# A change to a kernel

A Trainium2 kernel in Tile for eight cores. Each change is traced through the code before it is run; then its result is given, and at the end why.

## The inputs

From the reference program:

~~~python
D_MODEL = 1024
BATCH = 1
SEQ = 256
DEPTH = 1
CONV_DIM = 1024
CONV_K = 31
HG_HEADS = 8
HG_DK = 128
HG_DV = 128
HG_CHUNK = 64
HG_KDIM = HG_HEADS * HG_DK
HG_VDIM = HG_HEADS * HG_DV
OFF_CA = 0
OFF_CB = OFF_CA + CONV_DIM
OFF_Q = OFF_CB + CONV_DIM
OFF_F = OFF_Q + HG_KDIM
OFF_I = OFF_F + HG_KDIM
OFF_G = OFF_I + HG_VDIM
OFF_GC = OFF_G + HG_VDIM
OFF_GH = OFF_GC + D_MODEL
IN_COLS = OFF_GH + D_MODEL
N_EXPERTS = 32
TOP_K = 4
D_FF = 1024
SWIGLU_ALPHA = 1.702
SWIGLU_LIMIT = 7.0
MOE_BLOCK = 256
EPS = 1e-6
N_MOD = 6
kernel_name = "hybrid_conv_hgrn2_moe_adaln_block"
_drawn_inputs = setup_float32
def setup_float32(seed: int = 0) -> dict:
    key = jax.random.key(0)
    ks = jax.random.split(key, 24)
    n = jax.random.normal
    f32 = jnp.float32
    D, L = D_MODEL, DEPTH
    return {
        "x": n(ks[0], (BATCH, SEQ, D), f32),
        "c": n(ks[1], (BATCH, D), f32),
        "w_ada": n(ks[2], (L, D, N_MOD * D), f32) * (0.5 * D ** -0.5),
        "b_ada": n(ks[3], (L, N_MOD * D), f32) * 0.01,
        "g_mix": 1.0 + 0.02 * n(ks[4], (L, D), f32),
        "w_in": n(ks[5], (L, D, IN_COLS), f32) * D ** -0.5,
        "conv_dw": n(ks[6], (L, CONV_K, CONV_DIM), f32) * CONV_K ** -0.5,
        "conv_dw_bias": n(ks[7], (L, CONV_DIM), f32) * 0.01,
        "conv_ln_g": 1.0 + 0.02 * n(ks[8], (L, CONV_DIM), f32),
        "conv_ln_b": n(ks[9], (L, CONV_DIM), f32) * 0.01,
        "w_conv_out": n(ks[10], (L, CONV_DIM, D), f32) * CONV_DIM ** -0.5,
        "lb_param": n(ks[11], (L + 1, HG_KDIM), f32) * 0.5,
        "hgrn_norm_g": 1.0 + 0.02 * n(ks[12], (L, HG_DV), f32),
        "w_hgrn_out": n(ks[13], (L, HG_VDIM, D), f32) * HG_VDIM ** -0.5,
        "w_out": n(ks[14], (L, D, D), f32) * D ** -0.5,
        "g_ffn": 1.0 + 0.02 * n(ks[15], (L, D), f32),
        "w_router": n(ks[16], (L, D, N_EXPERTS), f32) * D ** -0.5,
        "b_router": n(ks[17], (L, N_EXPERTS), f32) * 0.01,
        "w1": n(ks[18], (L, N_EXPERTS, D, 2 * D_FF), f32) * D ** -0.5,
        "b1": n(ks[19], (L, N_EXPERTS, 2 * D_FF), f32) * 0.01,
        "w2": n(ks[20], (L, N_EXPERTS, D_FF, D), f32) * D_FF ** -0.5,
        "b2": n(ks[21], (L, N_EXPERTS, D), f32) * 0.01,
        "g_final": 1.0 + 0.02 * n(ks[22], (D,), f32),
    }
def setup_float32(seed=0):
    import zlib
    import numpy as np
    out = dict(_drawn_inputs(seed))
    spreads = {}
    factors = {'b_ada': 3.66,
     'g_mix': 6.29,
     'conv_dw_bias': 64.0,
     'conv_ln_g': 64.0,
     'conv_ln_b': 200.0,
     'hgrn_norm_g': 8.0,
     'g_ffn': 14.17,
     'b_router': 42.226,
     'b1': 55.27,
     'b2': 200.0,
     'g_final': 22.481}
    for name, (base, spread) in spreads.items():
        noise = np.random.default_rng([zlib.crc32(name.encode()), seed]).standard_normal(out[name].shape)
        drawn = base * np.exp(spread * noise) if base else spread * noise
        out[name] = __import__('jax').numpy.asarray(drawn.astype(out[name].dtype))
    for name, factor in factors.items():
        out[name] = (out[name] * factor).astype(out[name].dtype)
    return out
def setup_inputs():
    return {k: jnp.asarray(v).astype(jnp.bfloat16) for k, v in setup_float32(0).items()}
~~~

## The kernel

This version passes the check below. Parts that the changes do not touch are left out, as marked.

~~~python
import contextlib
import concourse.bass as bass
from concourse import mybir
BF = mybir.dt.bfloat16
F32 = mybir.dt.float32
ALU = mybir.AluOpType
ACTF = mybir.ActivationFunctionType
AX = mybir.AxisListType
RG = [list(range(8))]
ALL = ("core_a", "core_b", "hbm")
CAP = 128
NSLOT = 11
ENG = mybir.EngineType
def input_shard_spec():
    col3 = (None, None, ALL)
    col2 = (None, ALL)
    return {
        "conv_dw": col3, "conv_dw_bias": col2, "conv_ln_g": col2, "conv_ln_b": col2,
        "w_conv_out": col3, "lb_param": col2, "w_hgrn_out": col3, "w_out": col3,
        "w1": (None, ALL, None, None), "b1": (None, ALL, None),
        "w2": (None, ALL, None, None),
    }
def kernel(tc, ins, outs):
    nc = tc.nc
    V, S, G, T = nc.vector, nc.scalar, nc.gpsimd, nc.tensor
    chain = []
    gates = {}
    def bulk(out, in_, depth=4):
        d = nc.sync.dma_start(out=out, in_=in_)
        if len(chain) >= depth:
            tc.add_manual_dep(
                d.ins, chain[-depth].ins.name,
                mybir.DependencyInfo(mybir.DependencyClass.Sync, mybir.DependencyReason.DATA),
                reason="bulk pacing")
        g = gates.get(len(chain) - gates.get("base", 0))
        if g is not None:
            tc.add_manual_dep(
                d.ins, g.ins.name,
                mybir.DependencyInfo(mybir.DependencyClass.Sync, mybir.DependencyReason.DATA),
                reason="exchange first")
        chain.append(d)
        return d
    PERSIST = {"gf", "ident", "identf", "ones_b", "eps", "iota", "wr", "b1t", "b2t", "mod2", "A2",
               "ltri", "vt", "modl2", "ones_f", "pay", "sq", "x1r", "x1q", "ones_k", "whl", "wrs", "lc", "wz", "ga2r", "b1c", "m2s", "brz", "gfr", "sel4"}
    ALIAS = {"mTa": "x_sb", "oTa": "wadaA", "gg": "junkV"}
    with tc.sbuf_pool(name="sb", bufs=1) as sb, tc.sbuf_pool(name="wp", bufs=NSLOT) as wp, \
            tc.psum_pool(name="psU", bufs=2) as psU:
        cur = [contextlib.ExitStack()]
        early = cur[0].enter_context(tc.sbuf_pool(name="early", bufs=1))
        where = [early]
        def st(shape, dt, name):
            if name in PERSIST:
                return sb.tile(shape, dt, name=name, tag=name)
            n = 1
            for d in shape[1:]:
                n *= d
            if dt == F32 and n == 256 and shape[0] == 128 and where[0] is early:
                return early.tile(shape, dt, name=name, tag="t1k", bufs=20)
            return where[0].tile(shape, dt, name=name, tag=ALIAS.get(name, name))
        def mm(o, lhsT, rhs, start=True, stop=True):
            T.matmul(o, lhsT, rhs, start=start, stop=stop)
        x_sb = st([128, 2, 1024], BF, "x_sb")
        vrA = st([128, 128], BF, "vrA")
        S.dma_start(out=vrA[0:8, :], in_=ins["c"][0].rearrange("(k p) -> k p", p=128))
        vrB = st([128, 128], BF, "vrB")
        vrC = st([128, 128], BF, "vrC")
        vrD = st([128, 128], BF, "vrD")
        bulk(x_sb[:, 0], ins["x"][0, 0:128, :])
        S.dma_start(out=x_sb[:, 1], in_=ins["x"][0, 128:256, :])
        pid = nc.partition_id()
        b_ada_v = ins["b_ada"][0].rearrange("(k p) -> k p", p=128)
        wadaA = st([128, 8, 256], BF, "wadaA")
        wada_v = ins["w_ada"][0].rearrange("(k p) n -> p k n", p=128)
        bulk(wadaA[:], wada_v[:, :, bass.ds(pid * 256, 256)])
        nc.sync.dma_start(out=vrC[0:2, :], in_=b_ada_v[bass.ds(pid * 2, 2), :])
        win = st([128, 8, 8, 128], BF, "win")
        w_in_v = ins["w_in"][0].rearrange("(k p) (j c) -> j p k c", p=128, j=8)
        PA, PB, PQ, PF, PI, PG, PGC, PGH = range(8)
        def load_win(js):
            for j in js:
                for h in range(2):
                    bulk(win[:, j, h * 4:h * 4 + 4], w_in_v[j][:, h * 4:h * 4 + 4, bass.ds(pid * 128, 128)])
        load_win((PB,))
        load_win((PA, PF))
        nc.sync.dma_start(out=vrD[8:12, :], in_=b_ada_v[bass.ds(pid * 4 + 16, 4), :])
        load_win((PQ,))
        wadaB = st([128, 8, 512], BF, "wadaB")
        for h in range(4):
            bulk(wadaB[:, h * 2:h * 2 + 2], wada_v[:, h * 2:h * 2 + 2, bass.ds(pid * 512 + 2048, 512)])
        load_win((PG, PI, PGH, PGC))
        wco = st([128, 8, 128], BF, "wco")
        bulk(wco[:], ins["w_conv_out"][0].rearrange("(p k) n -> p k n", p=128))
        who = st([128, 8, 128], BF, "who")
        bulk(who[:], ins["w_hgrn_out"][0].rearrange("(p k) n -> p k n", p=128))
        wo = st([128, 8, 128], BF, "wo")
        bulk(wo[:], ins["w_out"][0].rearrange("(p k) n -> p k n", p=128))
        def load_expert(e):
            res = []
            if e == 0:
                gates["base"] = len(chain)
            dp = 4 if e == 0 else 6
            for q in range(4):
                t = wp.tile([128, 4096], BF, name=f"w1_{e}_{q}", tag="w")
                tv = t[:].rearrange("p (g k n) -> p g k n", g=2, k=8)
                for g in range(2):
                    for k0, k1 in ((0, 4), (4, 8)):
                        cut = (k0, k0 + 2, k1) if e == 0 and (q, g, k0) in ((1, 0, 4), (2, 1, 4)) else (k0, k1)
                        for ka, kb in zip(cut, cut[1:]):
                            bulk(tv[:, g, ka:kb],
                                 ins["w1"][0, e].rearrange("(k p) (g q n) -> g q p k n", p=128, g=2, q=4)[g, q][:, ka:kb], dp)
                res.append(tv)
            for q in range(2):
                t = wp.tile([128, 4096], BF, name=f"w2_{e}_{q}", tag="w")
                if e == 3:
                    tv = t[:].rearrange("p (f n) -> p f n", f=8)
                    for h in range(2):
                        for f0, f1 in ((0, 4), (4, 8)) if not (q and h) else ((0, 4), (4, 6), (6, 8)):
                            bulk(tv[:, f0:f1, h * 256:(h + 1) * 256],
                                 ins["w2"][0, e, f0 * 128:f1 * 128, q * 512 + h * 256:q * 512 + (h + 1) * 256]
                                 .rearrange("(f p) n -> p f n", p=128), dp)
                    res.append(tv)
                    continue
                tv = t[:].rearrange("p (f n) -> p f n", f=4)
                for h in range(4):
                    bulk(tv[:, h], ins["w2"][0, e, q * 512 + h * 128: q * 512 + (h + 1) * 128, :], dp)
                res.append(tv)
            return res
        man = contextlib.ExitStack()
        man.enter_context(tc.manual_schedule(engines={ENG.PE, ENG.Activation, ENG.DVE, ENG.SP}))
        man_pool = contextlib.ExitStack()
        man_pool.enter_context(tc.manual_schedule(engines={ENG.Pool}))
        S.preload_act_table_set("natural_log_exp_and_others")
        S.dma_start(out=vrB[0:31, :], in_=ins["conv_dw"][0])
        S.dma_start(out=vrB[31:32, :], in_=ins["conv_dw_bias"][:, :])
        S.dma_start(out=vrB[34:42, :], in_=ins["g_mix"][0].rearrange("(k p) -> k p", p=128))
        warms = []
        wz = st([128, 512], BF, "wz")
        V.memset(wz[:], 0.0)
        ident = st([128, 128], BF, "ident")
        identf = st([128, 128], F32, "identf")
        ones_f = st([128, 128], F32, "ones_f")
        ones_b = st([128, 128], BF, "ones_b")
        ones_k = st([128, 1], BF, "ones_k")
        eps = st([128, 1], F32, "eps")
        mask = st([128, 128], F32, "mask")
        ltri = st([128, 128], BF, "ltri")
        iota = st([128, CAP], BF, "iota")
        Kt = st([128, 2, 8, 8, 16], BF, "Kt")
        G.memset(ones_f[:], 1.0)
        G.affine_select(out=identf[:], in_=ones_f[:], pattern=[[1, 128]], compare_op=ALU.is_equal,
                        fill=0.0, base=0, channel_multiplier=-1)
        G.dma_start(out=vrB[32:34, :], in_=ins["lb_param"][:, :])
        V.tensor_copy(ident[:], identf[:])
        sta = st([128, 8, 4], F32, "sta")
        V.memset(sta[:, 0, 0:1], 0.0)
        mod2 = st([128, 8, 4], F32, "mod2")
        V.memset(mod2[:, 0, 0:1], 0.0)
        cTa = st([128, 8, 256], BF, "cTa")
        V.memset(cTa[:, 0, 0:1], 0.0)
        x1r = st([128, 8, 256], BF, "x1r")
        V.memset(x1r[:, 0, 0:1], 0.0)
        x1q = st([128, 8, 2], F32, "x1q")
        V.memset(x1q[:, 0, 0:1], 0.0)
        V.memset(eps[:], 1e-6)
        V.memset(ones_b[:], 1.0)
        V.memset(ones_k[:], 1.0 / 1024)
        b1t = st([16, 4, 128], BF, "b1t")
        b2t = st([32, 1024], BF, "b2t")
        brz = st([128, 32], BF, "brz")
        G.memset(brz[:], 0.0)
        G.affine_select(out=mask[:], in_=ones_f[:], pattern=[[1, 128]], compare_op=ALU.is_ge,
                        fill=0.0, base=0, channel_multiplier=-1)
        G.affine_select(out=ltri[:], in_=ones_f[:], pattern=[[1, 128]], compare_op=ALU.is_gt,
                        fill=0.0, base=0, channel_multiplier=-1)
        G.iota(iota[:], pattern=[[1, CAP]], base=-256, channel_multiplier=0, allow_small_or_imprecise_dtypes=True)
        man_pool.close()
        def sig_pre(src, shape, nm, op1=None, s2=None):
            xc = st(shape, F32, nm + "_xc")
            V.tensor_scalar(out=xc[:], in0=src, scalar1=-42.0, scalar2=None, op0=ALU.max)
            return xc
        def sig_post(out, xc):
            S.activation(xc[:], xc[:], ACTF.Exp, scale=-1.0)
            S.activation(xc[:], xc[:], ACTF.Ln, bias=1.0)
            S.activation(out, xc[:], ACTF.Exp, scale=-1.0)
        def rsqrt(out, src, scale=1.0):
            S.activation(out, src, ACTF.Ln, scale=scale, bias=eps[:])
            S.activation(out, out, ACTF.Exp, scale=-0.5)
        def allgather(dst, src, nm, pat="R p f -> S p R f"):
            with tc.collective(replica_groups=RG, shared_outs=[dst], sems=1, stream=nm) as cc:
                cc.remote_dma_broadcast_einops(dst, src, remote_sem=cc.sems[0], repeat=pat, sizes={"b": 8} if "b" in pat else None)
                cc.wait_inc(cc.sems[0], 16, acquire=[dst])
        PERM = "R (a b) f -> S (R a) b f"
        with tc.psum_pool(name="psA", bufs=6) as psA:
            def ps(shape, dt, name):
                if name in ("cv_ps", "ig_ps"):
                    return psU.tile(shape, dt, name=name, tag="u")
                return psA.tile(shape, dt, name=name, tag="a")
            def warm(n):
                w = ps([128, 512], F32, f"warm{len(warms)}")
                warms.append(w)
                for _ in range(n):
                    mm(w[:], wz[:, 0:128], wz[:])
            def proj(pst, j):
                for k in range(8):
                    mm(pst, win[:, j, k], hT[:, k], k == 0, k == 7)
            warm(5)
            vA_ps = ps([128, 8], BF, "vA_ps")
            T.transpose(vA_ps[:], vrA[0:8, :], ident[0:8, 0:8])
            warm(3)
            vtA = st([128, 8], F32, "vtA")
            V.tensor_copy(vtA[:], vA_ps[:])
            cT = vtA[:]
            ssx = st([128, 2], F32, "ssx")
            junk = st([128, 1024], BF, "junk")
            junkV = st([128, 1024], BF, "junkV")
            rsx = st([128, 2], F32, "rsx")
            csx = sig_pre(cT, [128, 8], "cs")
            S.activation(junk[:], x_sb[:, 0, :], ACTF.Square, accum_out=ssx[:, 0:1])
            V.scalar_tensor_tensor(out=junkV[:], in0=x_sb[:, 1, :], scalar=1.0, in1=x_sb[:, 1, :], op0=ALU.mult, op1=ALU.mult,
                                   accum_out=ssx[:, 1:2])
            csig = st([128, 8], F32, "csig")
            sig_post(csig[:], csx)
            rsqrt(rsx[:], ssx[:], 1.0 / 1024)
            chl = st([128, 8, 2], BF, "chl")
            cact = st([128, 8], F32, "cact")
            V.tensor_tensor(out=cact[:], in0=csig[:], in1=cT, op=ALU.mult)
            V.tensor_copy(chl[:, :, 0], cact[:])
            V.tensor_tensor(out=chl[:, :, 1], in0=cact[:], in1=chl[:, :, 0], op=ALU.subtract)
            dgx = st([128, 2, 2, 128], BF, "dgx")
            def dgx_lo(j):
                V.scalar_tensor_tensor(out=dgx[:, j, 1], in0=identf[:], scalar=rsx[:, j:j + 1], in1=dgx[:, j, 0],
                                       op0=ALU.mult, op1=ALU.subtract)
            for j in range(2):
                S.activation(dgx[:, j, 0], identf[:], ACTF.Copy, scale=rsx[:, j:j + 1])
            vC_ps = ps([128, 2], BF, "vC_ps")
            T.transpose(vC_ps[:], vrC[0:2, :], ident[0:2, 0:2])
            badaA = st([128, 2], F32, "badaA")
            V.tensor_copy(badaA[:], vC_ps[:])
            mdA_ps = ps([128, 2, 2], F32, "mdA_ps")
            for m in range(2):
                for k in range(8):
                    mm(mdA_ps[:, m, :], wadaA[:, k, m * 128:(m + 1) * 128], chl[:, k, :], k == 0, k == 7)
            dgx_lo(0)
            modlA = st([128, 2], F32, "modlA")
            V.tensor_tensor(out=modlA[:], in0=badaA[:], in1=mdA_ps[:, :, 0], op=ALU.add)
            V.tensor_tensor(out=modlA[:], in0=modlA[:], in1=mdA_ps[:, :, 1], op=ALU.add)
            mod1 = st([128, 8, 2], F32, "mod1")
            allgather(mod1[:], modlA[:], "mod")
            m1 = mod1[:].rearrange("p a b -> p (a b)")
            sh1, sc1 = m1[:, 0:8], m1[:, 8:16]
            dgx_lo(1)
            warm(1)
            vB_ps = ps([128, 42], BF, "vB_ps")
            T.transpose(vB_ps[:], vrB[0:42, :], ident[0:42, 0:42])
            vt = st([128, 42], F32, "vt")
            V.tensor_copy(vt[:], vB_ps[:])
            dw, dwb, gmix = vt[:, 0:31], vt[:, 31:32], vt[:, 34:42]
            xt = []
            for q in range(4):
                t = ps([128, 2, 256], F32, f"xt{q}")
                xt.append(t)
                for kk in range(2):
                    k = q * 2 + kk
                    for j in range(2):
                        for h in range(2):
                            mm(t[:, kk, j * 128:(j + 1) * 128], x_sb[:, j, k * 128:(k + 1) * 128], dgx[:, j, h], h == 0, h == 1)
            warm(1)
            dg = st([128, 31, 128], BF, "dg")
            def diag(eng, js):
                for j in js:
                    if eng is S:
                        S.activation(dg[:, j], ident[:], ACTF.Copy, scale=dw[:, j:j + 1])
                    else:
                        V.tensor_scalar(out=dg[:, j], in0=ident[:], scalar1=dw[:, j:j + 1], scalar2=None, op0=ALU.mult)
            diag(V, range(0, 4))
            diag(S, range(4, 8))
            A1 = st([128, 8], F32, "A1")
            a1 = V.scalar_tensor_tensor(out=A1[:], in0=sc1, scalar=1.0, in1=gmix, op0=ALU.add, op1=ALU.mult)
            def late_load(out, in_):
                after_a1(G.dma_start(out=out, in_=in_))
            def after_a1(d):
                tc.add_manual_dep(
                    d.ins, a1.ins.name,
                    mybir.DependencyInfo(mybir.DependencyClass.Sync, mybir.DependencyReason.DATA),
                    reason="after the first exchange")
            hT = st([128, 8, 256], BF, "hT")
            for k in range(8):
                if k // 2 % 2 == 0:
                    V.tensor_scalar(out=hT[:, k], in0=xt[k // 2][:, k % 2], scalar1=A1[:, k:k + 1], scalar2=sh1[:, k:k + 1],
                                    op0=ALU.mult, op1=ALU.add)
                else:
                    S.activation(hT[:, k], xt[k // 2][:, k % 2], ACTF.Identity, scale=A1[:, k:k + 1], bias=sh1[:, k:k + 1])
            late_load(out=vrD[0:8, :], in_=ins["g_ffn"][0].rearrange("(k p) -> k p", p=128))
            late_load(out=vrD[12:13, :], in_=ins["conv_ln_g"][:, :])
# ... lines 295 to 312 left out
            def projK(pst, j, ks):
                for n, k in enumerate(ks):
                    mm(pst, win[:, j, k], hT[:, k], n == 0, n == 7)
            KO = (0, 2, 1, 3, 4, 6, 5, 7)
# ... lines 317 to 328 left out
            S.activation(dl[:], dl[:], ACTF.Exp)
            S.activation(dl[:], dl[:], ACTF.Ln, bias=1.0)
            lb = st([128, 1], F32, "lb")
            S.activation(lb[:], dl[:, 1:2], ACTF.Exp, scale=-1.0)
# ... lines 333 to 345 left out
            L2 = st([128, 256], F32, "L2")
            S.activation(L1[:], Ez[:], ACTF.Ln, scale=lb[:], bias=1.0)
            S.activation(L2[:], Ez[:], ACTF.Ln, bias=1.0)
            diag(V, range(20, 27))
            diag(S, range(27, 31))
# ... lines 351 to 370 left out
            Kd = st([128, 2, 8, 16], BF, "Kd")
            S.activation(Kd[:].rearrange("p a b c -> p (a b c)"), kx[:], ACTF.Exp, scale=-1.0, bias=lomlb[:])
            R = st([128, 2, 8, 8], F32, "R")
            for tl in range(2):
# ... lines 375 to 386 left out
            SC = 128.0 ** -0.5
            Qt = st([128, 256], BF, "Qt")
            V.scalar_tensor_tensor(out=Qt[:], in0=q_ps[:], scalar=SC, in1=E1[:], op0=ALU.mult, op1=ALU.mult)
            def ktile(tl):
                for I in range(8):
                    V.tensor_tensor(out=Kt[:, tl, I, 0:I + 1], in0=Kd[:, tl, 0:I + 1],
                                    in1=Rb[:, tl, I, 0:I + 1].unsqueeze(2).to_broadcast([128, I + 1, 16]), op=ALU.mult)
            ktile(0)
            og_ps = ps([128, 2, 128], F32, "ig_ps")
            def igproj(t, pj):
                for j in range(2):
                    for k in range(8):
                        mm(t[:, j], hT[:, k, j * 128:(j + 1) * 128], win[:, pj, k], k == 0, k == 7)
# ... lines 400 to 408 left out
            ub16 = st([128, 2, 256], BF, "ub16")
            S.activation(ub16[:, 1], cv_ps[:], ACTF.Square, bias=dwb)
            S.activation(ub16[:, 0], cv_ps[:], ACTF.Identity, bias=dwb)
            st_ps = ps([128, 2, 2], F32, "st_ps")
            for j in range(2):
# ... lines 414 to 424 left out
            Eq = st([128, 128], F32, "Eq")
            S.activation(Eq[:], Gx[:, 129:257], ACTF.Exp, bias=nG[:, 0:1])
            Kf = st([128, 128], BF, "Kf")
            S.activation(Kf[:], k2[:], ACTF.Exp, scale=-1.0, bias=nG[:, 1:2])
            S.copy(ng[:], ng_ps[:])
            ktile(1)
# ... lines 431 to 450 left out
            S.copy(v_sb[:], iv_ps[:])
            S.activation(ogx[:], ogx[:], ACTF.Ln, bias=1.0)
            S.activation(sg[:], ogx[:], ACTF.Exp, scale=-1.0)
            at = st([128, 2, 128], BF, "at")
# ... lines 455 to 473 left out
            V.tensor_scalar(out=m2[:], in0=m2[:], scalar1=0.0, scalar2=None, op0=ALU.max)
            rsqrt(rsl[:, 0], m2[:])
            sso = st([128, 2], F32, "sso")
            S.activation(junk[:, 0:128], o_ps[:, 0], ACTF.Square, accum_out=sso[:, 0:1])
            S.activation(junk[:, 128:256], o_ps[:, 1], ACTF.Square, accum_out=sso[:, 1:2])
            rso = st([128, 2], F32, "rso")
            rsqrt(rso[:], sso[:], 1.0 / 128)
            V.tensor_tensor(out=sg[:], in0=sg[:], in1=og_ps[:], op=ALU.mult)
            V.tensor_tensor(out=rsl[:, 1], in0=lnv[:, :, 0], in1=rsl[:, 0], op=ALU.mult)
# ... lines 483 to 511 left out
            for h in hv:
                S.activation(us[:, h], us[:, h], ACTF.Exp, scale=-1.0, bias=lnc[:, 1:2])
            for h in hv:
                S.activation(us[:, h], us[:, h], ACTF.Ln, bias=1.0)
            for h in hv:
                S.activation(us[:, h], us[:, h], ACTF.Exp, scale=-1.0)
# ... lines 518 to 573 left out
            for h in range(2):
                for k in range(8):
                    mm(lc_ps[:], m2s[:, h, 8 + k:9 + k].to_broadcast([128, 128]), wr[:, k], h == 0 and k == 0, False)
            mm(lc_ps[:], ones_b[:], brz[:], False, True)
            lc = st([128, 32], F32, "lc")
            V.tensor_copy(lc[:], lc_ps[:])
            ga2r = st([128, 1024], F32, "ga2r")
            for q in range(2):
# ... lines 582 to 586 left out
                if q:
                    S.copy(ga2r[:, 512:1024], r_ps[:])
                else:
                    V.tensor_copy(ga2r[:, 0:512], r_ps[:])
            warm(4)
# ... lines 592 to 617 left out
            for j in range(2):
                for h in range(2):
                    for k in range(8):
                        mm(lg_ps[:, j], x1a[:, k, j * 128:(j + 1) * 128], whl[:, h, k],
                           h == 0 and k == 0, h == 1 and k == 7)
            rs2 = st([128, 2], F32, "rs2")
            V.tensor_reduce(out=rs2[:], in_=x1q[:].rearrange("p r j -> p j r"), axis=AX.X, op=ALU.add)
            rsqrt(rs2[:], rs2[:])
            lgt = st([128, 2, 32], F32, "lgt")
            top = st([128, 2, 8], F32, "top")
# ... lines 628 to 665 left out
            def onehot(e0, n):
                V.tensor_tensor(out=Pr[:, e0:e0 + n], in0=iota[:].unsqueeze(1).unsqueeze(1).to_broadcast([128, n, 2, CAP]),
                                in1=pos[:, :, e0:e0 + n].rearrange("p j e -> p e j").unsqueeze(3).to_broadcast([128, n, 2, CAP]),
                                op=ALU.is_equal)
# ... lines 670 to 674 left out
            def modulate(eng, k, dst, src):
                if eng is V:
                    V.tensor_scalar(out=dst, in0=src, scalar1=A2[:, k:k + 1], scalar2=sh2[:, k:k + 1], op0=ALU.mult, op1=ALU.add)
                else:
                    S.activation(dst, src, ACTF.Identity, scale=A2[:, k:k + 1], bias=sh2[:, k:k + 1])
            for h in range(2):
                g_ps = ps([128, 4, CAP], F32, f"g0_ps{h}")
# ... lines 682 to 685 left out
                for kk in range(4):
                    modulate(S if h == 0 else V, h * 4 + kk, xg[:, h * 4 + kk, 0:CAP], g_ps[:, kk])
            sel = st([128, 2, 32], BF, "sel")
            V.tensor_tensor(out=sel[:], in0=lgt[:], in1=top[:, :, 3:4].to_broadcast([128, 2, 32]), op=ALU.is_ge)
# ... lines 690 to 697 left out
            W = [None] * 4
            acts = [None] * 4
            def w1_mm(e, q):
                if e == 0 and q == 0:
                    for i in range(4):
                        W[i] = load_expert(i)
                if q == 0:
                    acts[e] = late.tile([128, 8, CAP], BF, name=f"act{e}", tag="act", bufs=2)
                u = psU.tile([128, 4, CAP], F32, name=f"u{e}_{q}", tag="u")
# ... lines 707 to 712 left out
            def w1_act(e, q, u):
                gl = late.tile([128, 2, CAP], F32, name=f"gl{e}_{q}", tag="gl", bufs=2)
                ln = late.tile([128, 2, CAP], F32, name=f"ln{e}_{q}", tag="lin", bufs=2)
# ... lines 716 to 718 left out
                sg_ = late.tile([128, 2, CAP], F32, name=f"sg{e}_{q}", tag="sgm", bufs=2)
# ... lines 720 to 725 left out
            def gather_rest(ks):
                for k in ks:
                    g_ps = ps([128, 3, CAP], F32, f"g_ps{k}")
                    for j in range(2):
                        mm(g_ps[:], x1t[:, j, k * 128:(k + 1) * 128], Pr[:, 1:4, j], j == 0, j == 1)
                    modulate(V if k in (0, 2, 6) else S, k, xg[:, k, CAP:], g_ps[:].rearrange("p e c -> p (e c)"))
            gather_rest(range(0, 4))
            u00 = w1_mm(0, 0)
# ... lines 734 to 737 left out
            V.tensor_scalar(out=flag[:], in0=fmax[:], scalar1=float(CAP), scalar2=None, op0=ALU.is_gt)
            S.preload_act_table_set("sigmoid_and_others")
            ws_ps = ps([CAP, 4, 2], F32, "ws_ps")
            for e in range(4):
# ... lines 742 to 751 left out
        def bias_weights():
            V.tensor_tensor(out=wall[:], in0=ex[:], in1=sume[:].unsqueeze(2).to_broadcast([128, 2, 32]), op=ALU.mult)
            V.tensor_copy(wahl[:, :, 0], wall[:])
            V.tensor_tensor(out=wahl[:, :, 1], in0=wall[:], in1=wahl[:, :, 0], op=ALU.subtract)
        def bias_rows(psY):
            w_ps = psY.tile([32, 2, 2, 128], BF, name="w_ps", tag="y0")
            for j in range(2):
                for h in range(2):
                    T.transpose(w_ps[:, j, h], wahl[:, j, h], ident[:])
            for j in range(2):
                V.tensor_copy(wT[:, :, :, j], w_ps[:, j, :, bass.ds(pid * 16, 16)])
        def own_rows():
            for j in range(2):
                V.tensor_copy(x1s[:, :, :, j], x1a[:, :, bass.ds(pid * 16 + j * 128, 16)])
        def final_constants(psY):
            gf_ps = psY.tile([128, 256], F32, name="gf_ps", tag="y0")
            mm(gf_ps[:], sel4[:], gfr[:])
            V.tensor_copy(gf[:], gf_ps[:])
            bx_ps = psY.tile([128, 256], BF, name="bx_ps", tag="y1")
            for k in range(8):
                c, kk = k // 2, k % 2
                T.transpose(bx_ps[c * 32:(c + 1) * 32, kk * 128:(kk + 1) * 128],
                            x1s[:, k].rearrange("p a j -> p (a j)"), ident[:])
            V.tensor_copy(bx[:], bx_ps[:])
            G.memset(grp[:], 0.0)
            for c in range(4):
                for d in range(4):
                    G.tensor_scalar(out=grp[c * 32:(c + 1) * 32, d * 32:(d + 1) * 32],
                                    in0=identf[c * 32:(c + 1) * 32, c * 32:(c + 1) * 32],
                                    scalar1=1.0 / 1024, scalar2=None, op0=ALU.mult)
            G.memset(selr[:], 0.0)
            rsel = st([128, 16], F32, "rsel")
            V.tensor_reduce(out=rsel[:], in_=identf[:].rearrange("p (r a) -> p a r", a=16), axis=AX.X, op=ALU.add)
            for j in range(2):
                V.tensor_copy(selr[:, j, :, j], rsel[:])
        w1_act(0, 0, u00)
        x1s = st([128, 8, 16, 2], BF, "x1s")
        bx = st([128, 256], BF, "bx")
        mo = [st([128, 2, n], BF, f"mo{i}") for i, n in enumerate((512, 256, 256))]
        with tc.psum_pool(name="psY", bufs=1) as psY:
            acc = [psY.tile([128, 2, 256], F32, name=f"acc{i}", tag=f"acc{i}") for i in range(4)]
            ys = [None] * 4
            def y_alloc(e):
                y = None
                if e < 3:
                    y = [psY.tile([CAP, 512], F32, name=f"y{e}_{c}", tag=f"y{c}") for c in range(2)]
                ys[e] = late.tile([CAP, 1024], BF, name=f"ysb{e}", tag="ysb", bufs=2)
                return y, ys[e]
            def y_stage(e, y, ysb):
                if e < 3:
                    for f in range(8):
                        for c in range(2):
                            mm(y[c][:], acts[e][:, f], W[e][4 + f // 4][:, f % 4, c * 512:(c + 1) * 512], f == 0, f == 7)
                    for c in range(2):
                        V.scalar_tensor_tensor(out=ysb[:, c * 512:(c + 1) * 512], in0=y[c][:], scalar=wsl[:, e:e + 1],
                                               in1=ga2r[0:CAP, c * 512:(c + 1) * 512], op0=ALU.mult, op1=ALU.mult)
                else:
                    yt = [[psY.tile([CAP, 256], F32, name=f"y3_0{h}", tag=f"y{h}") for h in range(2)],
                          [psU.tile([CAP, 256], F32, name=f"y3_1{h}", tag="u") for h in range(2)]]
                    def part(c, h, fs):
                        for f in fs:
                            mm(yt[c][h][:], acts[e][:, f], W[e][4 + c][:, f, h * 256:(h + 1) * 256], f == 0, f == 7)
                    def scale(c, h):
                        lo = c * 512 + h * 256
                        V.scalar_tensor_tensor(out=ysb[:, lo:lo + 256], in0=yt[c][h][:], scalar=wsl[:, e:e + 1],
                                               in1=ga2r[0:CAP, lo:lo + 256], op0=ALU.mult, op1=ALU.mult)
                    for h in range(2):
                        part(0, h, range(0, 6))
                    for h in range(2):
                        part(0, h, range(6, 8))
                    scale(0, 0)
                    scale(0, 1)
                    part(1, 0, range(0, 4))
                    comb(e, 0)
                    drain(0)
                    part(1, 0, range(4, 8))
                    scale(1, 0)
                    comb(e, 1)
                    drain(1)
                    part(1, 1, range(0, 8))
                    scale(1, 1)
                    comb(e, 2)
                    drain(2)
                    comb(e, 3)
                    drain(3)
            def comb(e, i):
                for j in range(2):
                    mm(acc[i][:, j], Cm[:, e, j * 128:(j + 1) * 128], ys[e][:, i * 256:(i + 1) * 256], e == 0 and j == 0, e == 3 and j == 1)
            def drain(i):
                t, lo = (mo[0], i * 256) if i < 2 else (mo[i - 1], 0)
                (V.tensor_copy if i == 1 else S.copy)(t[:, :, lo:lo + 256], acc[i][:])
            def overflow():
                N = 256 - CAP
                H = N // 2
                ovf = late.tile([128, 2, 1024], F32, name="ovf", tag="ovf")
                V.memset(ovf[:], 0.0)
                io = late.tile([128, N], BF, name="io", tag="io")
                G.iota(io[:], pattern=[[1, N]], base=CAP - 256, channel_multiplier=0, allow_small_or_imprecise_dtypes=True)
                w1v = ins["w1"][0].rearrange("e (k p) (g q n) -> e q g p k n", p=128, g=2, q=4)
                w2v = ins["w2"][0].rearrange("e (q f p) n -> e q p f n", p=128, q=4)
                b1v = b1c[:].rearrange("p e (g q j) -> p e q g j", g=2, q=4)
                with tc.For_i(0, 4, 1) as e, tc.For_i(0, 4, 1) as q:
                    t1 = late.tile([128, 2, 8, 256], BF, name="t1", tag="wov")
                    for g in range(2):
                        G.dma_start(out=t1[:, g], in_=w1v[bass.ds(e, 1), bass.ds(q, 1)][0, 0, g])
                    t2 = late.tile([128, 2, 1024], BF, name="t2", tag="wo2")
                    G.dma_start(out=t2[:], in_=w2v[bass.ds(e, 1), bass.ds(q, 1)][0, 0])
                    bq = late.tile([128, 2, 2], F32, name="bq", tag="bq")
                    V.tensor_copy(bq[:].unsqueeze(1).unsqueeze(1), b1v[:, bass.ds(e, 1), bass.ds(q, 1)])
                    pr = late.tile([128, 2, N], BF, name="pr", tag="pro")
                    V.tensor_tensor(out=pr[:], in0=io[:].unsqueeze(1).to_broadcast([128, 2, N]),
                                    in1=pos[:, :, bass.ds(e, 1)].to_broadcast([128, 2, N]), op=ALU.is_equal)
                    xv = late.tile([128, 8, N], BF, name="xv", tag="xv")
                    for k in range(8):
                        g_ps = psY.tile([128, N], F32, name=f"gv{k}", tag=f"y{k % 2}")
                        for j in range(2):
                            mm(g_ps[:], x1t[:, j, k * 128:(k + 1) * 128], pr[:, j], j == 0, j == 1)
                        modulate(V, k, xv[:, k], g_ps[:])
                    we = late.tile([128, 2, 2], BF, name="we", tag="we")
                    V.tensor_copy(we[:].unsqueeze(3), whl2[:, :, :, bass.ds(e, 1)])
                    w_ps = psY.tile([H, 2, 2], F32, name="wv_ps", tag="y0")
                    for h in range(2):
                        for j in range(2):
                            mm(w_ps[:, h], pr[:, j, h * H:(h + 1) * H], we[:, j], j == 0, j == 1)
                    wv = late.tile([H, 2], F32, name="wv", tag="wvs")
                    V.tensor_reduce(out=wv[:], in_=w_ps[:], axis=AX.X, op=ALU.add)
                    c_ps = psY.tile([H, 2, 256], BF, name="cv_ps2", tag="y1")
                    for h in range(2):
                        for j in range(2):
                            T.transpose(c_ps[:, h, j * 128:(j + 1) * 128], pr[:, j, h * H:(h + 1) * H], ident[:])
                    cv = late.tile([H, 2, 256], BF, name="cv", tag="cvs")
                    V.tensor_copy(cv[:], c_ps[:])
                    u = [psY.tile([128, 2, N], F32, name=f"uv{g}", tag=f"y{g}") for g in range(2)]
                    for g in range(2):
                        for jj in range(2):
                            for k in range(8):
                                mm(u[g][:, jj], t1[:, g, k, jj * 128:(jj + 1) * 128], xv[:, k], k == 0, k == 7)
                    gl = late.tile([128, 2, N], F32, name="glv", tag="glv")
                    ln = late.tile([128, 2, N], F32, name="lnv", tag="lnv")
                    for jj in range(2):
                        V.tensor_scalar(out=gl[:, jj], in0=u[0][:, jj], scalar1=bq[:, 0, jj:jj + 1], scalar2=7.0, op0=ALU.add, op1=ALU.min)
                        V.tensor_scalar(out=ln[:, jj], in0=u[1][:, jj], scalar1=bq[:, 1, jj:jj + 1], scalar2=8.0, op0=ALU.add, op1=ALU.min)
                    sv = late.tile([128, 2, N], F32, name="sv", tag="sv")
                    S.activation(sv[:], gl[:], ACTF.Sigmoid, scale=1.702)
                    V.scalar_tensor_tensor(out=ln[:], in0=ln[:], scalar=-6.0, in1=gl[:], op0=ALU.max, op1=ALU.mult)
                    av = late.tile([128, 2, N], BF, name="av", tag="av")
                    V.tensor_tensor(out=av[:], in0=ln[:], in1=sv[:], op=ALU.mult)
                    yv = late.tile([H, 2, 1024], BF, name="yv", tag="yvs")
                    for h in range(2):
                        for c in range(2):
                            y = psY.tile([H, 512], F32, name=f"yv{h}{c}", tag=f"y{c}")
                            for f in range(2):
                                mm(y[:], av[:, f, h * H:(h + 1) * H], t2[:, f, c * 512:(c + 1) * 512], f == 0, f == 1)
                            V.scalar_tensor_tensor(out=yv[:, h, c * 512:(c + 1) * 512], in0=y[:], scalar=wv[:, h:h + 1],
                                                   in1=ga2r[0:H, c * 512:(c + 1) * 512], op0=ALU.mult, op1=ALU.mult)
                    for j in range(2):
                        for c in range(2):
                            o = psY.tile([128, 512], F32, name=f"ov{j}{c}", tag=f"y{c}")
                            for h in range(2):
                                mm(o[:], cv[:, h, j * 128:(j + 1) * 128], yv[:, h, c * 512:(c + 1) * 512], h == 0, h == 1)
                            d = ovf[:, j, c * 512:(c + 1) * 512]
                            V.tensor_tensor(out=d, in0=d, in1=o[:], op=ALU.add)
                ov = late.tile([128, 2, 1024], BF, name="ov", tag="ov")
                V.tensor_copy(ov[:], ovf[:])
                for i in range(4):
                    for j in range(2):
                        mm(acc[i][:, j], ident[:], ov[:, j, i * 256:(i + 1) * 256], False, False)
            for e in range(4):
                for q in range(4):
                    if e or q:
                        u = w1_mm(e, q)
                        if e == 3 and q == 0:
                            with tc.If(big):
                                overflow()
                        w1_act(e, q, u)
                    if e and q == 0:
                        for i in range(4):
                            comb(e - 1, i)
                    if e == 1 and q == 0:
                        big = nc.values_load(flag[0:1, 0:1], min_val=0, max_val=1)
                    if e == 0 and q == 2:
                        bias_weights()
                    if e == 1 and q == 1:
                        bias_rows(psY)
                    if e == 2 and q == 0:
                        V.tensor_tensor(out=b2g[:], in0=b2t[:], in1=ga2r[0:32], op=ALU.mult)
                    if e == 1 and q == 2:
                        own_rows()
                    if e == 2 and q == 1:
                        final_constants(psY)
                if e == 3:
                    S.preload_act_table_set("natural_log_exp_and_others")
                y_stage(e, *y_alloc(e))
        rv = []
        for c, t in enumerate(mo):
            r = st([128, 2, (512, 256, 256)[c]], BF, f"rv{c}")
            rv.append(r)
            with tc.collective(replica_groups=RG, shared_outs=[r[:]], sems=1, stream=f"a2a{c}") as cc:
                cc.remote_dma_broadcast_einops(r[:].rearrange("p j d -> p (j d)"), t[:].rearrange("p j d -> p (j d)"),
                                               remote_sem=cc.sems[0], rearrange="R (S a) f -> S (R a) f")
                cc.wait_inc(cc.sems[0], 16, acquire=[r[:]])
        with tc.psum_pool(name="psF", bufs=1) as psF:
            f_ps = psU.tile([128, 256], F32, name="f_ps", tag="u")
            for c in range(4):
                o = f_ps[c * 32:(c + 1) * 32, :]
                mm(o, ident[:, c * 32:(c + 1) * 32], bx[:], True, False)
                for h in range(2):
                    mm(o, wT[:, h].rearrange("p a j -> p (a j)"), b2g[:, c * 256:(c + 1) * 256], False, False)
            for c in range(4):
                o = f_ps[c * 32:(c + 1) * 32, :]
                for j in range(2):
                    mm(o, selr[:, j].rearrange("p a b -> p (a b)"), rv[max(c - 1, 0)][:, j, (c == 1) * 256:(c == 1) * 256 + 256], False, j == 1)
            junk2 = st([128, 256], F32, "junk2")
            ssf2 = st([128, 1], F32, "ssf2")
            S.activation(junk2[:], f_ps[:], ACTF.Square, accum_out=ssf2[:])
            fg = st([128, 256], F32, "fg")
            V.tensor_tensor(out=fg[:], in0=f_ps[:], in1=gf[:], op=ALU.mult)
            s_ps = psF.tile([128, 1], F32, name="s_ps")
            T.matmul(s_ps[:], grp[:], ssf2[:], start=True, stop=True)
            rsf = st([128, 1], F32, "rsf")
            rsqrt(rsf[:], s_ps[:])
            fo = st([128, 256], BF, "fo")
            S.activation(fo[:, 0:128], fg[:, 0:128], ACTF.Copy, scale=rsf[:])
            V.tensor_scalar(out=fo[:, 128:256], in0=fg[:, 128:256], scalar1=rsf[:], scalar2=None, op0=ALU.mult)
        fa = st([128, 8, 256], BF, "fa")
        for h in range(4):
            allgather(fa[h * 32:(h + 1) * 32], fo[h * 32:(h + 1) * 32], f"fin{h}")
        for c in range(4):
            eng = nc.sync if c % 2 == 0 else nc.scalar
            eng.dma_start(out=outs[0][0].rearrange("(r m) d -> m r d", m=32)[:, :, c * 256:(c + 1) * 256],
                          in_=fa[c * 32:(c + 1) * 32])
        man.close()
        cur[0].close()
~~~

## The check

Each version is built for the chip and then run in the instruction-level simulator with its race detector on. The run must end, and the outputs must be finite and agree with the reference within bounds. A version can fail by a data race, a semaphore race, a deadlock, NaN or inf, wrong values, a read of memory that it has not written, or a refusal by the build. The simulator fills memory that was never written with NaN and refuses most reads of bytes that still belong to an earlier tile. Tile gives a tile its slot at its first write; tiles of one tag take their slots in the order in which the code first writes them, while other ready work may be reordered; a deadlock over slots is found when the kernel is built.

## Change 1, to the kernel above

~~~diff
--- before.py
+++ after.py
@@ -114,7 +114,7 @@
                 if e == 3:
                     tv = t[:].rearrange("p (f n) -> p f n", f=8)
                     for h in range(2):
-                        for f0, f1 in ((0, 4), (4, 8)) if not (q and h) else ((0, 4), (4, 6), (6, 8)):
+                        for f0, f1 in ((0, 4), (4, 8)) if not (q and h) else ((0, 4), (4, 6), (6, 7), (7, 8)):
                             bulk(tv[:, f0:f1, h * 256:(h + 1) * 256],
                                  ins["w2"][0, e, f0 * 128:f1 * 128, q * 512 + h * 256:q * 512 + (h + 1) * 256]
                                  .rearrange("(f p) n -> p f n", p=128), dp)
@@ -969,7 +969,7 @@
             s_ps = psF.tile([128, 1], F32, name="s_ps")
             T.matmul(s_ps[:], grp[:], ssf2[:], start=True, stop=True)
             rsf = st([128, 1], F32, "rsf")
-            rsqrt(rsf[:], s_ps[:])
+            G.tensor_scalar(out=rsf[:], in0=s_ps[:], scalar1=1e-6, scalar2=-0.5, op0=ALU.add, op1=ALU.pow)
             fo = st([128, 256], BF, "fo")
             S.activation(fo[:, 0:128], fg[:, 0:128], ACTF.Copy, scale=rsf[:])
             V.tensor_scalar(out=fo[:, 128:256], in0=fg[:, 128:256], scalar1=rsf[:], scalar2=None, op0=ALU.mult)
~~~

### Trace

1. The diff, hunk by hunk.
 - Hunk 1, in `load_expert`, branch `e == 3`: for `q == 1, h == 1` the cut list `((0, 4), (4, 6), (6, 8))` becomes `((0, 4), (4, 6), (6, 7), (7, 8))`. It touches the tile `w2_3_1` (tag "w", pool `wp`, 11 slots), the list `chain`, and the DRAM tensor `w2`.
 - Hunk 2, in the final block: `rsqrt(rsf[:], s_ps[:])`, two ScalarE activations, becomes one `G.tensor_scalar` with `in0=s_ps[:]`, `out=rsf[:]`, ops add and pow. It touches `s_ps` ([128, 1] F32, pool `psF`, a PSUM pool) and `rsf` ([128, 1] F32, SBUF).

2. Hunk 1, coverage. For q=1, h=1 the destination is `tv[:, f0:f1, 256:512]` with f ranges 0-4, 4-6, 6-7, 7-8. Together these are 0..8 with no gap and no overlap, as before. The source rows for the last two are `f0 * 128:f1 * 128` = 768:896 and 896:1024, columns 512+256 = 768 to 1024. The `rearrange("(f p) n -> p f n", p=128)` gives [128, 1, 256], and the destination slice `tv[:, 6:7, 256:512]` is also [128, 1, 256]. The shapes match, and the last index 1024 equals D_FF.

3. Hunk 1, pacing. Does an extra entry in `chain` shift a dependency into a cycle? In `bulk`, each new DMA waits on `chain[-depth]`, an earlier DMA, with depth 6 for e=3. Piece (7, 8) is the last bulk of the last expert, since `W[i] = load_expert(i)` runs i = 0..3 once. Its predecessor six back is q=1, h=0's (4, 8) or a near neighbour: counting back from (7, 8): (6, 7), (4, 6), (0, 4) of h=1, then (4, 8), (0, 4) of h=0. The sixth is therefore h=0's (0, 4). This is an earlier DMA into the same tile, so no backward edge arises.

4. Hunk 1, gates. `gates.get(len(chain) - gates.get("base", 0))` is keyed by position from the base. The code that fills `gates` is in left-out lines. Only an index at the very end of the chain is new, because nothing is appended after it, so the earlier positions keep their gates. Whether a key equals that final index cannot be read from the printed lines, and the number is far from the start of the expert loads.

5. Hunk 1, readers. `part(1, 1, range(0, 8))` reads `W[e][4 + c][:, f, 256:512]` for f = 6 and 7; each of these is now written by its own DMA. Tile tracks the tile's accesses and generates the waits, so the matmul at f=7 waits for the (7, 8) piece. The number of "w" tiles is unchanged at six per expert, so slot rotation is unchanged too.

6. Hunk 2, arithmetic. Old: `S.activation(out, src, ACTF.Ln, scale=scale, bias=eps[:])` then Exp with scale -0.5, that is (s + 1e-6)^-0.5. New: add 1e-6, pow -0.5: the same function. `s_ps` is a sum of squares times 1/1024, so the base is positive. The values would be right if the instruction could execute.

7. Hunk 2, operand placement. Where does `s_ps` live? `with tc.psum_pool(name="psF", bufs=1) as psF` and `s_ps = psF.tile([128, 1], F32, name="s_ps")`; `T.matmul(s_ps[:], grp[:], ssf2[:], start=True, stop=True)` writes it, and TensorE writes PSUM only. So `in0` is a PSUM operand. Which engine is `G`? `V, S, G, T = nc.vector, nc.scalar, nc.gpsimd, nc.tensor`: it is GpSimd. The Trainium skill's "PSUM — Partial Sum Buffer" page states that GpSimd has no PSUM read or write ports and that any GpSimd operation with a PSUM operand fails the back end's verifier. Routing by the scheduler does not rescue it, because the engine is named explicitly rather than left to `nc.any`.

8. Could an existing GpSimd line contradict this? The printed ones are `G.memset(grp[:], 0.0)`, `G.tensor_scalar(out=grp[...], in0=identf[...])`, the `affine_select` and `iota` calls, and DMAs; all their operands are SBUF or DRAM tiles. None reads a PSUM tile, so nothing printed shows such a read being accepted.

9. Hunk 2, remaining points. `rsf` is fully written before the activation and `V.tensor_scalar` read it, and Tile orders Pool to those readers. Pool was taken out of manual scheduling by `man_pool.close()`, which does not alter the operand's memory.

10. Weighing. The recut of `w2` is covered and ordered. The GpSimd read of `s_ps` is illegal on every schedule and is met at build time, before any simulated value. The forecast is a refusal by the build.

Verdict before the run: the build refuses it (chance of passing: 3 in 100).

### Result

The version was refused by the build.

~~~text
AssertionError: tensor_scalar on nc.gpsimd: op0=add and op1=pow must each be one of bypass, add, subtract, mult, max, min, is_equal, is_gt, is_ge, is_le, is_lt, the Pool engine's TENSOR_SCALAR op set (neuron-cc: NCC_IXCG966 "Instruction engine check failed (Pool)"; a bit-vector op pair is a Vector-engine-only form there, NCC_IBIR766). not_equal and the bit-vector ops run on nc.vector.tensor_scalar; divide, pow, mod and abs_max on neither engine's tensor_scalar
~~~

## Why change 1 failed

Another version passed the same check. Against the failing version:

~~~diff
--- before.py
+++ after.py
@@ -940,7 +940,7 @@
                     if e == 2 and q == 1:
                         final_constants(psY)
                 if e == 3:
-                    S.preload_act_table_set("natural_log_exp_and_others")
+                    S.preload_act_table_set("abs_reciprocal_sqrt_and_small")
                 y_stage(e, *y_alloc(e))
         rv = []
         for c, t in enumerate(mo):
@@ -969,7 +969,7 @@
             s_ps = psF.tile([128, 1], F32, name="s_ps")
             T.matmul(s_ps[:], grp[:], ssf2[:], start=True, stop=True)
             rsf = st([128, 1], F32, "rsf")
-            G.tensor_scalar(out=rsf[:], in0=s_ps[:], scalar1=1e-6, scalar2=-0.5, op0=ALU.add, op1=ALU.pow)
+            S.activation(rsf[:], s_ps[:], ACTF.Abs_reciprocal_sqrt, bias=eps[:])
             fo = st([128, 256], BF, "fo")
             S.activation(fo[:, 0:128], fg[:, 0:128], ACTF.Copy, scale=rsf[:])
             V.tensor_scalar(out=fo[:, 128:256], in0=fg[:, 128:256], scalar1=rsf[:], scalar2=None, op0=ALU.mult)
~~~

The message names the op pair. The changed line is `G.tensor_scalar(out=rsf[:], in0=s_ps[:], scalar1=1e-6, scalar2=-0.5, op0=ALU.add, op1=ALU.pow)`, and `G` is `nc.gpsimd`. By the message, both ops of a Pool `tensor_scalar` must come from a list that holds add but not pow, so the assertion fires when the instruction is built. It adds that pow is on neither engine's `tensor_scalar`, so naming `V` instead would not have helped. That rule comes from the message.

The same line breaks a second rule, from the Trainium skill's PSUM page: GpSimd cannot access PSUM, and `s_ps` is a tile of the PSUM pool `psF`, written by `T.matmul`. The message does not mention the operand, so the op check met the line first; a refusal for the operand alone is not run.

The repair's second hunk removes both: `S.activation(rsf[:], s_ps[:], ACTF.Abs_reciprocal_sqrt, bias=eps[:])` uses ScalarE, which may read PSUM, and keeps the 1e-6 through `eps`. It cures the line rather than silencing the check. The first hunk only changes which table set is preloaded, to suit the new function.

On a chip. The build refuses this version, so no program exists and nothing reaches a chip.

The trace in hindsight. The forecast came true, but by a cause the message does not report. Step 7 decided it on the PSUM operand of `G.tensor_scalar`; the message rejects `op1=pow`. The operand fault is real by the Trainium skill and stands in the same line, and the passing version does not have it.

Step 6 is the gap: it checked only the arithmetic of add and pow, and left the pair's legality on Pool untested.

Step 3 is false in "The sixth is therefore h=0's (0, 4)": its own list gives (6, 7), (4, 6), (0, 4), (4, 8), (0, 4) as five, so the sixth back is q=1, h=0's predecessor, q=0, h=1's (4, 8), in tile `w2_3_0`. The dependency is still on an earlier DMA, but not one into the same tile. Step 4 rested on left-out gate lines; the repair keeps hunk 1 and passes. Step 8's list of printed GpSimd lines is incomplete: it omits `G.memset` of `ones_f`, `brz` and `selr`; these read no tile, so its conclusion stands.

To carry over. When an operation moves to GpSimd as a `tensor_scalar`, check each ALU op against that engine's `tensor_scalar` set (pow is in neither engine's, by the message) as well as whether any operand lies in PSUM.
